# A change to a kernel

A Trainium2 kernel in raw Bass. Each change is traced through the code before it is run; then its result is given, and at the end why.

## The inputs

From the reference program:

~~~python
D_MODEL = 1024
BATCH = 1
SEQ = 256
DEPTH = 2
D_FF = 2816
RET_HEADS = 4
RET_QK_DIM = 128
RET_V_DIM = 128
RET_CHUNK = 128
MLA_HEADS = 8
MLA_NOPE = 64
MLA_ROPE = 32
MLA_V = 64
Q_LORA = 256
KV_LORA = 128
Q_BLOCK = 128
ROPE_THETA = 10000.0
EPS = 1e-6
RET_Q_W = RET_HEADS * RET_QK_DIM
RET_V_W = RET_HEADS * RET_V_DIM
IN_SPLITS = [RET_Q_W, RET_Q_W, RET_V_W, RET_V_W, Q_LORA, KV_LORA, MLA_ROPE]
IN_WIDTH = sum(IN_SPLITS)
IN_OFFSETS = list(np.cumsum(IN_SPLITS)[:-1])
MIX_WIDTH = RET_HEADS * RET_V_DIM + MLA_HEADS * MLA_V
DEPTH_2 = 1
GRID_W = 64
ATTN_HEADS = 8
ATTN_KV_HEADS = 2
GQA_GROUP = ATTN_HEADS // ATTN_KV_HEADS
HEAD_DIM = 64
ROPE_AXIS_DIM = HEAD_DIM // 2
HGRN_HEADS = 4
HGRN_DK = 128
HGRN_DV = 128
HGRN_CHUNK = 32
HGRN_SCALE = HGRN_DK ** -0.5
N_GROUPS = 4
EXPERTS_PER_GROUP = 8
N_EXPERTS = N_GROUPS * EXPERTS_PER_GROUP
TOP_K = 2
D_EXPERT = 512
ATTN_Q_W = ATTN_HEADS * HEAD_DIM
ATTN_KV_W = ATTN_KV_HEADS * HEAD_DIM
HGRN_K_W = HGRN_HEADS * HGRN_DK
def setup_inputs(seed=0):
    out = dict(first_inputs(seed))
    for name, value in second_inputs(seed + 1).items():
        if name != "x":
            out[name + "_2"] = value
    return out
def setup_inputs(seed=0):
    import zlib
    import numpy as np
    out = dict(_drawn_inputs(seed))
    spreads = {}
    factors = {'ret_head_norm': 3.318,
     'q_lat_norm': 7.483,
     'kv_lat_norm': 6.282,
     'qn_nope': 5.081,
     'qn_rope': 8.0,
     'kn_nope': 8.0,
     'kn_rope': 8.0,
     'g_mix_2': 3.902,
     'q_norm_2': 8.0,
     'k_norm_2': 8.0,
     'hgrn_norm_2': 18.97,
     'lb_fwd_2': 3.49,
     'lb_bwd_2': 3.903,
     'b_router_group_2': 30.456,
     'b_router_expert_2': 64.0,
     'g_ffn_2': 8.0,
     'w_router_group_2': 3.465,
     'w_router_expert_2': 3.402,
     'w_exp_gate_2': 3.228,
     'w_exp_up_2': 3.019,
     'w_exp_down_2': 3.013}
    for name, (base, spread) in spreads.items():
        noise = np.random.default_rng([zlib.crc32(name.encode()), seed]).standard_normal(out[name].shape)
        drawn = base * np.exp(spread * noise) if base else spread * noise
        out[name] = __import__('jax').numpy.asarray(drawn.astype(out[name].dtype))
    for name, factor in factors.items():
        out[name] = (out[name] * factor).astype(out[name].dtype)
    return out
~~~

## The kernel

This version passes the check below. Parts that the changes do not touch are left out, as marked.

~~~python
import math
from contextlib import ExitStack
import numpy as np
import concourse.bass as bass
from concourse import mybir
ACT = mybir.ActivationFunctionType
ALU = mybir.AluOpType
F32 = mybir.dt.float32
F32R = mybir.dt.float32r
I32 = mybir.dt.int32
AX = mybir.AxisListType.X
P = 128
D = 1024
S = 256
T = S // P
KC = D // P
# ... lines 17 to 21 left out
HALF = 1024
# ... lines 23 to 27 left out
QD = NOPE + ROPE
# ... lines 29 to 32 left out
GH, GD, GC = 4, 128, 32
NCH = S // GC
CPT = P // GC
BATCH_MIX2 = 10
MID_ROOTS = 6
NG, EG, NE, FE = 4, 8, 32, 512
BS = 32
Q = P // BS
MAXB = 2 * S // BS + NE
FK = FE // P
# ... lines 43 to 48 stand in the diff
    m, c = np.arange(P)[:, None, None], np.arange(S)[None, None, :]
    rel = (c - m).astype(np.float64)
    decay = np.where(rel >= 0, np.exp(np.maximum(rel, 0) * lg[None, :, None]), 0.0) * RD ** -0.5
    keep = np.where(np.arange(P)[:, None] >= np.arange(P)[None, :], 0.0, -1e30)
    mask = np.concatenate([keep, np.zeros((P, P)), keep], axis=1)
    inv = [1.0 / (np.float32(10000.0) ** (np.arange(0, d, 2, dtype=np.float32) / np.float32(d))) for d in (RD, ROPE)]
    freq = np.broadcast_to(np.concatenate(inv).astype(np.float32), (P, NF))
    ids = [np.repeat(np.arange(S // 64), 64), np.tile(np.arange(64), S // 64)]
    fr = np.float32(10000.0) ** (-np.arange(0, AD // 2, 2, dtype=np.float32) / np.float32(AD // 2))
    angle = np.concatenate([i.astype(np.float32)[:, None] * fr for i in ids], axis=1)
    axial = np.stack([np.cos(angle), np.sin(angle)]).reshape(2, T, P, AD // 2).transpose(2, 0, 1, 3)
    same = np.arange(P)[:, None] // GC == np.arange(P)[None, :] // GC
    later = np.arange(P)[None, :] >= np.arange(P)[:, None]
    reach = np.stack([same & later, same & later.T], axis=1).astype(np.int32)
    carry = np.broadcast_to((np.arange(HALF) % GC != 0).astype(np.float32), (P, HALF))
    p, k = np.arange(P)[:, None], np.arange(MAXB + 1)[None, :]
    slots = p % BS + BS * k
    ids = np.arange(NE)[None, :]
    parts = [ids - 64, BS * k, slots, BS * np.arange(1, S // BS)[None, :], ids]
    route = np.concatenate([np.broadcast_to(w, (P, w.shape[1])) for w in parts], axis=1).astype(np.float32)
    before = np.triu(np.ones((P, P)), 1)
    square = np.concatenate([before, np.ones((P, P))], axis=1).astype(np.float32)
    return {"route": np.ascontiguousarray(route), "square": square, "axial": np.ascontiguousarray(axial.astype(np.float32)), "reach": reach, "carry": np.ascontiguousarray(carry),
            "ident": np.eye(P, dtype=np.float32), "decay": decay.astype(np.float32),
            "causal": mask.astype(np.float32), "freq": np.ascontiguousarray(freq)}
TWO_PI = (6.28125, 1.9350051879882812e-3, 3.019916050561733e-7)
PI_BELOW = 3.1415925
def program(nc, a, out, stages):
    with ExitStack() as ctx:
# ... lines 78 to 83 left out
        def at(name, shape, kb, dt=F32):
            return nc.alloc_sbuf_tensor_at(name, shape, dt, offset=base + int(kb * KB))
        raw = at("raw", [P, 2, 3, 2 * HALF], 0)
        whi = at("whi", [P, SLOTS, HALF], 48, F32R)
        wlo = at("wlo", [P, SLOTS, HALF], 72, F32R)
        x = at("x", [P, T, D], 96)
        xn = at("xn", [P, T, D], 104)
        hboth = at("hboth", [P, KC, 2, S], 112, F32R)
        hhi, hlo = hboth[:, :, 0, :], hboth[:, :, 1, :]
        gain = at("gain", [P, D], 108)
# ... lines 94 to 96 left out
        gcols = at("gcols", [P, len(NORMS), KC], 207)
# ... lines 98 to 122 left out
        qkT = [at(f"qkT{o}", [P, RH, S], kb) for o, kb in enumerate((170, 104))]
# ... lines 124 to 138 left out
        state = [[at(f"state{d}{s_}", [P, GH * GD], kb + 16 * d if s_ < 6 else 172 + 2 * d)
                  for s_, kb in enumerate((128, 130, 136, 138, 140, 142, 0))] for d in range(2)]
# ... lines 141 to 143 left out
        carry = at("carry", [P, HALF], 172)
# ... lines 145 to 163 left out
        a_pT = [at(f"a_pT{j}", [P, AKV, 2 * S], kb) for j, kb in enumerate((176, 180, 184, 168))]
        gate = [at(f"gate{c}", [P, T, 512], kb) for c, kb in enumerate((160, 164, 132, 140))]
# ... lines 166 to 174 left out
        sin_m = at("sin_m", [P, T, ROPE // 2], 199.125)
        g_ret = at("g_ret", [P, RH * RD], 199.25)
        g_lat = at("g_lat", [P, LAT], 201.25)
        g_q = at("g_q", [P, ROPE], 202.75)
        g_k = at("g_k", [P, ROPE], 203.125)
        small = at("small", [P, 6, 64], 203.5)
        gate_b = at("gate_b", [P, 2, S], 150)
        up_b = at("up_b", [P, 2, S], 152)
# ... lines 183 to 189 stand in the diff
        logits = at("logits", [P, T, LOGITS], 120)
        pick = at("pick", [P, T, 2, NE], 120.5)
        both = at("both", [P, T, NE], 122)
        place = at("place", [P, T, 2, NE], 122.25)
        e8 = at("e8", [P, T, NE], 122.75)
        g4 = at("g4", [P, T, 6, NG], 123)
        x8 = at("x8", [P, T, 6, EG], 123.25)
        blocks = at("blocks", [P, 3, NE], 123.75)
        fcum = at("fcum", [P, NE + 1], 125)
        cum = at("cum", [P, NE + 1], 124.25, I32)
        one = at("one", [P, T, 12], 124.5)
        diag = at("diag", [P, 8, P], 194.75)
        y_sb = at("y_sb", [P, D // Q], 206)
        h_e = at("h_e", [P, KC, BS], 121)
        e_th = at("e_th", [P, FE // Q], 202.25)
        e_sg = at("e_sg", [P, FE // Q], 202.75)
        e_hid = at("e_hid", [P, FE // Q], 126)
        e_hidT = at("e_hidT", [P, FK, BS], 126.5)
        take = at("take", [P, T, BS], 125.75)
        logitsT = at("logitsT", [P, S], 127)
        logits_odd = at("logits_odd", [P, S], 202.25)
        hits = at("hits", [P, 2 * T, BS], 125.25)
        w_router = at("w_router", [P, KC, LOGITS], 200)
        b_router = at("b_router", [P, LOGITS], 201.25)
        route = at("route", [P, 2 * NE + 2 * (MAXB + 1) + S // BS - 1], 192.5)
# ... lines 215 to 218 left out
        rel = at("rel", [P, 2 * T, MAXB + 1], 201.4375)
# ... lines 220 to 233 left out
        consts_loaded = sem("consts_loaded")
# ... lines 235 to 354 left out
        gu_landed = [sem(f"gu_landed{e}") for e in range(RING)]
        gu_rest_landed = [sem(f"gu_rest_landed{e}") for e in range(RING)]
        gu_half_done = sem("gu_half_done")
        down_landed = [sem(f"down_landed{e}") for e in range(RING)]
# ... lines 359 to 368 left out
        ydown_done = sem("ydown_done")
# ... lines 370 to 393 left out
        def turned(i):
            return KC * i
# ... lines 396 to 415 left out
        def mid_jobs(l):
            w, uq, ukv, wo = a["w_in"], a["w_uq"], a["w_ukv"], a["w_o"]
            jobs = []
            def rows_of(c0, n):
                for k in range(2):
                    jobs.append((w[l, k * 512:(k + 1) * 512, c0:c0 + n].rearrange("(k p) n -> p k n", p=P), 2 * n))
# ... lines 422 to 429 left out
            for k in (2, 3, 0, 1):
                jobs.append((wo[l, k * S:(k + 1) * S, :].rearrange("(k p) (c n) -> p c k n", p=P, n=512), HALF))
            return jobs
        def mix2_jobs():
            w, wa, wh, wo = (a[n + "_2"] for n in ("w_in", "w_attn_branch", "w_hgrn_branch", "w_out"))
            jobs = []
            for c0, n in [(1280, 512), (1792, 512), (768, 512), (2304, 512), (0, 512), (2816, 512), (512, 256),
                          (3328, 512), (3840, 512), (4352, 512), (4864, 512)]:
                for k in range(2):
                    jobs.append((w[0, k * 512:(k + 1) * 512, c0:c0 + n].rearrange("(k p) n -> p k n", p=P), 2 * n))
            for ww in (wh, wa):
                for c in range(2):
                    jobs.append((ww[0, :, c * 512:(c + 1) * 512].rearrange("(k p) n -> p k n", p=P), HALF))
            for k in range(2):
                for c in range(2):
                    jobs.append((wo[0, k * 512:(k + 1) * 512, c * 512:(c + 1) * 512].rearrange("(k p) n -> p k n", p=P), HALF))
# ... lines 446 to 453 left out
        def landed_view(par, st, job, half):
            r = raw[:, par, job % 3, :]
            if st[0] == "ffn":
                if job < 2:
                    return r.rearrange("p (k f) -> p k f", f=2 * P)[:, :, half * P:(half + 1) * P]
                return r[:, half * HALF:(half + 1) * HALF]
# ... lines 460 to 472 left out
        def _(sp):
# ... lines 474 to 477 left out
            def load_constants():
                sp.dma_start(decay[:], a["decay"]).then_inc(consts_loaded, 16)
                sp.dma_start(causal[:], a["causal"]).then_inc(consts_loaded, 16)
            def ffn_batch(i, par, cols, wait):
                _, l, n = plan[i][0]
                wg, wu, wd = (a[f"ffn{n}_w_{w}"] for w in ("gate", "up", "down"))
                for j in range(3):
                    if wait is not None:
                        sp.wait_ge(lo_ready, wait[j])
                    if j < 2:
                        src = (wg, wu)[j][l, :, bass.ds(cols * 2 * P, 2 * P)].rearrange("(k p) f -> p k f", p=P)
                        dst = raw[:, par, j, :].rearrange("p (k f) -> p k f", f=2 * P)
                    else:
                        src = wd[l, bass.ds(cols * 2 * P, 2 * P), :].rearrange("(h p) n -> p h n", p=P)
                        dst = raw[:, par, j, :].rearrange("p (h n) -> p h n", n=D)
                    sp.dma_start(dst, src).then_inc(raw_landed[par][j], 16)
            def mid_batch(i, k, wait):
                par = (plan[i][1] + k) % 2
                for j in range(3):
                    if wait is not None:
                        sp.wait_ge(lo_ready, wait[j])
                    src, n = (mid_jobs(plan[i][0][1]) if plan[i][0][0] == "mid" else mix2_jobs())[3 * k + j]
                    dst = raw[:, par, j, 0:2 * n]
                    if len(src.shape) == 3:
                        dst = dst.rearrange("p (k n) -> p k n", n=src.shape[2])
                    if len(src.shape) == 4:
                        dst = dst.rearrange("p (c k n) -> p c k n", c=src.shape[1], n=src.shape[3])
                    sp.dma_start(dst, src).then_inc(raw_landed[par][j], 16)
            for i, (st, b, m) in enumerate(plan):
                before = [None if i == 0 else last_use(i - 1, batches(i - 1) - 2 + k) for k in range(2)]
                if st[0] == "ffn":
# ... lines 509 to 512 left out
                        load_constants()
                    with sp.Fori(0, 4) as r:
                        for k in range(2):
                            ffn_batch(i, (b + 3 + k) % 2, r * 2 + (3 + k), [w + r * 12 for w in last_use(i, k + 1)])
                else:
                    for k in range(batches(i)):
                        mid_batch(i, k, before[k] if k < 2 else last_use(i, k - 2))
# ... lines 520 to 535 stand in the diff
                st, b, m = plan[last]
# ... lines 537 to 556 stand in the diff
                piece(jobs - 6)
                sp.wait_ge(mh_ready, 2)
                sp.wait_ge(ptr_ready, 8 * kinds("mid") + 6)
                kept_part(0, kept_landed)
                piece(jobs - 5)
                sp.wait_ge(ptr_ready, 8 * kinds("mid") + 8)
# ... lines 563 to 569 stand in the diff
                gate_up_part(2, 2, 4, 5, consts_loaded)
                sp.wait_ge(yt_ready, 6)
                gate_up_part(2, 2, 1, 2, consts_loaded)
                piece(jobs - 3)
                sp.wait_ge(merged_ready, 4)
                gate_up_part(2, 2, 5, 6, gu_rest_landed[2])
                sp.wait_ge(yt_ready, 8)
                gate_up_part(2, 2, 2, 4, gu_landed[2])
                sp.wait_ge(split_used, OPEN + mid_pos(last, jobs - 3, 0) + 1)
                gate_up_part(1, 1, 0, 2, consts_loaded)
                gate_up_part(1, 1, 6, 8, consts_loaded)
                piece(jobs - 2)
                piece(jobs - 1)
# ... lines 583 to 589 stand in the diff
                sp.wait_ge(xn_ready, T)
                sp.wait_ge(logits_done, 4)
                kept_part(2, kept_landed)
                sp.wait_ge(cum_ready, 1)
                for j in range(RING):
# ... lines 595 to 611 stand in the diff
                        sp.wait_ge(x_ready, 4 * len(stages) - 2 * (T - 1 - t))
                    elif h == 0:
                        sp.wait_ge(x_ready, 4 * len(plan) + t + 1)
                    else:
                        sp.wait_ge(xn_ready, 2 * T + t + 1)
                    sp.dma_start(out[0, t * P:(t + 1) * P, h * 512:(h + 1) * 512],
                                 (xn if moe else x)[:, t, h * 512:(h + 1) * 512]).then_inc(stored, 16)
            sp.wait_ge(stored, 32 * T)
        @block.gpsimd
        def _(gp):
# ... lines 622 to 624 left out
            def rsqrt(w, y=r, c0=0):
                means[0] += 1
                gp.wait_ge(mean_ready, means[0])
                nc.gpsimd.tensor_tensor(y[:, 0:w], small[:, 1, c0:c0 + w], minus_half[:, 0:w], ALU.pow).then_inc(root_ready, 1)
# ... lines 629 to 633 left out
            for i, (st, b, m) in enumerate(plan):
                if st[0] == "mix2":
                    gp.wait_ge(x_ready, 4 * (i - 1))
                    for dst, src in [(axial[:], a["axial"]), (lb_in[:], a["lb_cols"]), (carry[:], a["carry"]), (reach[:], a["reach"]),
# ... lines 638 to 640 left out
                        gp.dma_start(dst, src).then_inc(m2_loaded, 16)
# ... lines 642 to 646 left out
                    for e in range(2):
                        weights = g_64[:, e, :].rearrange("p (o d s) -> p o d s", o=1, s=2)
                        for c, (o, k) in enumerate([(0, 0), (1, 1), (1, 0), (0, 1)]):
# ... lines 650 to 655 left out
                if st[0] == "mid":
                    if last_mid is not None:
# ... lines 658 to 662 left out
                    for dst, src in [
# ... lines 664 to 666 left out
                    ]:
                        gp.dma_start(dst, src.broadcast_to([P, dst.shape[1]])).then_inc(mgain_loaded, 16)
                    for o, name in enumerate(("qn_nope", "kn_nope")):
# ... lines 670 to 673 left out
                    for o, turn in enumerate((cos_m, sin_m)):
# ... lines 675 to 698 left out
            if moe:
                gp.wait_ge(msc_ready, MH * kinds("mid") + 8)
                for dst, src in [
# ... lines 702 to 705 left out
                ]:
                    gp.dma_start(dst, src).then_inc(tables_loaded, 16)
                gp.wait_ge(yt_ready, 4)
                gp.dma_start(gain[:], a["g_ffn_2"][0:1, :].broadcast_to([P, D])).then_inc(tables_loaded, 16)
                rsqrt(T, nr[:, 0, :])
        @block.scalar
        def _(act):
            def split_hi(st, par, value, job, half, m, slot, inc=1):
                act.wait_ge(raw_landed[par][job % 3], value)
                if not (isinstance(m, int) and m < SLOTS):
# ... lines 716 to 718 left out
            def norm_columns(i):
                if i == 0:
                    act.wait_ge(rest_loaded, 32)
                for k in range(KC):
# ... lines 723 to 732 left out
            def first_splits(i):
                st, b, m = plan[i]
                for o, (job, half) in enumerate([(0, 0), (1, 0), (0, 1), (1, 1)]):
                    split_hi(st, b % 2, batch_value(b, 0), job, half, first4(m)[o], first4(m)[o], 2 if o == 1 else 1)
            def ffn(i):
# ... lines 738 to 742 left out
                def window(c, o, r, last=False):
# ... lines 744 to 752 left out
                    for j in range(2):
                        split_hi(plan[i + 1][0] if last else st, (b + k + 1) % 2, batch_value(b + k + 1, r),
# ... lines 755 to 759 left out
                with act.Fori(0, 5) as r:
                    for o in range(4):
                        window(r * 4 + o, o, r)
                for o in (20, 21):
                    window(o, o, 0, last=True)
            def splitter(i):
                st, b, m = plan[i]
                done = [0]
                def splits(upto):
                    for o in range(done[0], upto + 1):
# ... lines 770 to 775 left out
                    done[0] = upto + 1
                return splits
            def mixer(i):
# ... lines 779 to 783 left out
                def turned_heads(o, t):
                    if o:
                        act.wait_ge(gkq_ready, 2 * z + 2)
                    for hh in range(2):
                        act.wait_ge(mtr_ready, 8 * z + 4 * o + 2 * t + hh + 1)
                        dst = (qfT, kfT)[o][0:QD, 4 * hh:4 * hh + 4, t * P:(t + 1) * P]
                        src = bank[(4, 6)[t] + hh][0:QD, :].rearrange("p (h c) -> p h c", c=P)
                        if o:
                            ins = nc.scalar.activation(dst, src, ACT.Identity, scale=gkq[0:QD, 2:3])
                        else:
                            ins = nc.scalar.activation(dst, src, ACT.Copy)
# ... lines 795 to 894 left out
            def mixer2(i):
# ... lines 896 to 899 left out
                def per_head(out, in_, scale, bias, func, d, ready):
                    for h in range(GH):
                        ins = nc.scalar.activation(out[:, h, :], in_[:, h, :], func, bias=bias[:, d, h:h + 1],
                                                   scale=scale if isinstance(scale, float) else scale[:, d, h:h + 1])
# ... lines 904 to 913 left out
                def factors(d):
# ... lines 915 to 920 left out
                    last = GC - 1 if d == 0 else 0
                    nc.scalar.activation(dec[:, d, :, :], g_l[d][:].rearrange("p h (n c) -> p h n c", c=GC)[:, :, :, last],
# ... lines 923 to 946 left out
                def high(g, k0, k1, cols, src):
                    act.wait_ge(yt_ready, g + 1)
                    nc.scalar.activation(hhi[:, k0:k1, cols], src[:].rearrange("p (k c) -> p k c", k=k1 - k0), ACT.Copy).then_inc(yhi_ready, 1)
# ... lines 950 to 1044 left out
            def experts(i):
# ... lines 1046 to 1077 left out
                total = act.value_load(cum[0:1, NE:NE + 1], min_val=NE, max_val=MAXB)
                with act.Fori(0, total) as k:
                    act.wait_ge(gu_done, k + 1)
                    nc.scalar.activation(e_th[:], bank[4][:, 0:P], ACT.Tanh, scale=0.5).then_inc(eth_ready, 1)
                    act.wait_ge(ydown_done, k + 1)
                    nc.scalar.activation(y_sb[:], bank[5][:, 0:D // Q], ACT.Copy).then_inc(y_copied, 1)
# ... lines 1084 to 1093 left out
            for i, (st, b, m) in enumerate(plan):
# ... lines 1095 to 1107 left out
        def _(dve):
# ... lines 1109 to 1120 left out
            def first_splits(i, part):
                st, b, m = plan[i]
                for o, (job, half) in list(enumerate([(0, 0), (1, 0), (0, 1), (1, 1)]))[part]:
# ... lines 1124 to 1143 left out
            def mean_eps(c0, c1, n):
                return nc.vector.tensor_scalar(small[:, 1, c0:c1], small[:, 0, c0:c1], 1.0 / n, EPS, ALU.mult, ALU.add)
            def norm_columns(i):
                if i == 0:
                    dve.wait_ge(rest_loaded, 32)
                for k in range(KC):
# ... lines 1150 to 1153 left out
            def norm_mean(i):
                dve.wait_ge(squares_ready, 2 * i + 2)
                root([mean_eps(0, T, D)])
# ... lines 1157 to 1173 left out
            def update_row(i, scale, t):
                for h in range(2):
                    result(i, t, h)
                    by = nr[:, scale, t:t + 1] if isinstance(scale, int) else scale
# ... lines 1178 to 1183 left out
            def ffn(i):
# ... lines 1185 to 1188 left out
                def window(c, o, last=False):
# ... lines 1190 to 1208 left out
                    for j in range(2):
                        split_lo(plan[i + 1][0] if last else st, (b + k + 1) % 2, j, o % 2,
# ... lines 1211 to 1214 left out
                with dve.Fori(0, 5) as r:
                    for o in range(4):
                        window(r * 4 + o, o)
                for o in (20, 21):
                    window(o, o, last=True)
                update_x(i, 1)
            def splitter(i):
                st, b, m = plan[i]
                done = [0]
                def splits(upto):
                    for o in range(done[0], upto + 1):
# ... lines 1226 to 1231 left out
                    done[0] = upto + 1
                return splits
            def sum_squares(c0, src, n):
                return nc.vector.tensor_reduce(small[:, 0, c0:c0 + n], src, AX, ALU.add)
            def mixer(i):
# ... lines 1237 to 1254 left out
                def per_head(c0, n):
                    return r[:, c0:c0 + n].rearrange("p (g o) -> p g o", o=1)
# ... lines 1257 to 1298 left out
                for t in range(T):
                    for o, (c0, c1) in enumerate([(0, S), (S, LAT)]):
                        nc.vector.scalar_tensor_tensor(latn[:, t, c0:c1], b4[:, t, c0:c1],
                                                       r[:, 2 * o + t:2 * o + t + 1], g_lat[:, c0:c1],
# ... lines 1303 to 1409 left out
            def mixer2(i):
# ... lines 1411 to 1445 left out
                def state_exponents(d):
                    last = GC - 1 if d == 0 else 0
                    dve.wait_ge(t2_ready, 3 * d + 2)
                    nc.vector.tensor_tensor(chunks(g_z[d]), column(g_l[d], last), chunks(g_z[d]), ALU.subtract).then_inc(t2_ready, 1)
                def weigh(d):
# ... lines 1451 to 1455 left out
                    for n, (h0, h1) in enumerate(halves(d)):
# ... lines 1457 to 1503 left out
                def low(g, k0, k1, cols, src):
                    dve.wait_ge(yhi_ready, g + 1)
                    nc.vector.tensor_tensor(hlo[:, k0:k1, cols], src[:].rearrange("p (k c) -> p k c", k=k1 - k0),
                                            hhi[:, k0:k1, cols].bitcast(F32), ALU.subtract).then_inc(ylo_ready, 1)
# ... lines 1508 to 1645 left out
                nc.vector.tensor_tensor(w_router[:], w_router[:], gcols[:, i + 1, :].rearrange("p (k o) -> p k o", o=1).broadcast_to([P, KC, LOGITS]),
# ... lines 1647 to 1654 left out
            def experts(i):
                low = route[:, 0:NE]
                c = NE
                first_slot = route[:, c:c + MAXB + 1]
                c += MAXB + 1
                slot_of = route[:, c:c + MAXB + 1]
                c += MAXB + 1
                c += S // BS - 1
# ... lines 1663 to 1676 left out
                root([mean_eps(0, T, D)])
# ... lines 1678 to 1691 left out
                V.memset(cum[:, 0:1].bitcast(F32), 0.0)
# ... lines 1693 to 1726 left out
                V.tensor_tensor(hits[:, 0:T, :], iota.rearrange("p (o s) -> p o s", o=1).broadcast_to([P, T, BS]),
                                before_me[:, :, 0:1].broadcast_to([P, T, BS]), ALU.is_equal).then_inc(take_step, 1)
                dve.wait_ge(take_step, 1)
                V.tensor_tensor(take[:], hits[:, 0:T, :], both[:, :, 0:1].broadcast_to([P, T, BS]), ALU.mult).then_inc(take_ready, 1)
                dve.wait_ge(counts_done, 2)
                link(V.tensor_scalar(blocks[:, 0, :], bank[7][:, 0:NE], 1.0, (BS - 1) / 2, ALU.max, ALU.add))
                link(V.tensor_scalar(blocks[:, 1, :], blocks[:, 0, :], 1.0 / BS, ROUNDER, ALU.mult, ALU.add))
                link(V.tensor_tensor_scan(fcum[:, 1:NE + 1], blocks[:, 1, :], blocks[:, 2, :], 0.0, ALU.add, ALU.subtract))
                V.tensor_copy(cum[:, 1:NE + 1], fcum[:, 1:NE + 1]).then_inc(cum_ready, 1)
                def slots_to_columns(value_):
                    dve.wait_ge(gathered, value_)
                    V.transpose(h_e[:].rearrange("p k s -> p (k s)"), bank[6][:, 0:D // Q]).then_inc(he_ready, 1)
                slots_to_columns(1)
                first_block = fcum[:, 0:NE].rearrange("p (o n) -> p o n", o=1).broadcast_to([P, T, NE])
                link(V.scalar_tensor_tensor(e8[:], first_block, float(BS), bank[5][:, 0:T * NE].rearrange("p (t n) -> p t n", t=T),
# ... lines 1742 to 1744 left out
                link(V.tensor_tensor(rel[:].rearrange("p (t e) m -> p t e m", e=2),
                                     one[:, :, 2:4].rearrange("p t (e o) -> p t e o", o=1).broadcast_to([P, T, 2, MAXB + 1]),
                                     first_slot.rearrange("p (a o m) -> p a o m", a=1, o=1).broadcast_to([P, T, 2, MAXB + 1]), ALU.subtract))
                def tokens_to_slots(kk, value_):
                    V.tensor_tensor(hits[:], iota.rearrange("p (o s) -> p o s", o=1).broadcast_to([P, 2 * T, BS]),
                                    rel[:, :, kk].broadcast_to([P, 2 * T, BS]), ALU.is_equal).then_inc(take_step, 1)
# ... lines 1751 to 1753 left out
                for v, col in enumerate((2, 3)):
# ... lines 1755 to 1757 left out
                total = dve.value_load(cum[0:1, NE:NE + 1], min_val=NE, max_val=MAXB)
                with dve.Fori(0, total) as k:
                    tokens_to_slots(bass.ds(k + 1, 1), k + 2)
# ... lines 1761 to 1769 left out
                    V.scalar_tensor_tensor(give[:], rows4[:, 0, :], slot_of[:, bass.ds(k, 1)], rows4[:, 2, :], ALU.is_equal, ALU.mult)
                    V.scalar_tensor_tensor(give2[:], rows4[:, 1, :], slot_of[:, bass.ds(k, 1)], rows4[:, 3, :],
# ... lines 1772 to 1794 left out
            for i, (st, b, m) in enumerate(plan):
# ... lines 1796 to 1814 left out
        def _(pe):
            def three(o, sh, sl, mh, ml, first, last, shared=False):
                nc.tensor.matmul(o, sh, mh, start=first, stop=False, skip_group_check=shared)
                nc.tensor.matmul(o, sh, ml, start=False, stop=False, skip_group_check=shared)
                return nc.tensor.matmul(o, sl, mh, start=False, stop=last, skip_group_check=shared)
# ... lines 1820 to 1840 left out
            def ffn(i):
# ... lines 1842 to 1847 left out
                def low_products(out_, wl, mm, used):
                    pe.wait_ge(lo_ready, mm + 1)
                    for k in range(KC):
                        ins = nc.tensor.matmul(out_[:, 0:S], wl[:, k, :], hhi[:, k, :], start=False, stop=k == KC - 1,
                                               skip_group_check=True)
                    ins.then_inc(split_used, used)
                def gate_up(o, mg, mu, sg_, su_, scale=False):
                    for e, (mm, slot) in enumerate([(mg, sg_), (mu, su_)]):
                        wh, wl = parts(slot)
                        out_ = (G_, U_)[e][o % 2]
                        if scale and e == 0:
                            row_scale(i)
                        pe.wait_ge(lo_ready, mm + 1)
                        for k in range(KC):
                            high_product(out_, wh, k)
                        low_products(out_, wl, mm, 1)
                def first_gate_up(mg, mu):
                    gate, up = ((G_[0], *parts(mg), mg, 1), (U_[0], *parts(mu), mu, 2))
                    for both in ([(gate,), (up,)] if i == 0 else [(gate, up)]):
                        for _, _, _, mm, _ in both:
                            pe.wait_ge(hi_ready, mm + 1)
                        for k in range(KC):
# ... lines 1870 to 1872 left out
                    for out_, _, wl, mm, used in (gate, up):
                        low_products(out_, wl, mm, used)
                def down(c, o, mm, slot, first, last, used=1):
                    pe.wait_ge(lo_ready, mm + 1)
                    pe.wait_ge(actlo_ready, base + c + 1)
                    wh, wl = whi[:, slot % SLOTS, :], wlo[:, slot % SLOTS, :]
                    for t in range(T):
                        for h in range(2):
                            ins = three(Y[2 * t + h][:], act_hi[:, o % 2, t * P:(t + 1) * P],
                                        act_lo[:, o % 2, t * P:(t + 1) * P],
                                        wh[:, h * 512:(h + 1) * 512], wl[:, h * 512:(h + 1) * 512], first, last)
                            if last:
                                ins.then_inc(y_ready, 1)
                    if not last:
                        ins.then_inc(split_used, used)
                f4 = first4(m)
                first_gate_up(f4[0], f4[1])
                gate_up(1, f4[2], f4[3], f4[2], f4[3], scale=True)
                def chunk(c, o, first=False):
                    down(c, o, m + 3 * c, m + 3 * o, first, False)
                    gate_up(o, m + 3 * c + 1, m + 3 * c + 2, m + 3 * o + 1, m + 3 * o + 2)
                chunk(0, 0, True)
                chunk(1, 1)
                with pe.Fori(0, 9) as r:
                    for o in range(2, 4):
                        chunk(r * 2 + o, o)
                down(20, 20, m + 60, m + 60, False, False)
                down(21, 21, m + 63, m + 63, False, True)
            def mixer(i):
                st, b, m = plan[i]
                z = kind_index(i)
                def use(ins, job, half):
                    last = (job, half) == (3 * batches(i) - 1, 1)
                    ins.then_inc(y_ready if last else split_used, 2 if (job, half) == (1, 0) else 1)
# ... lines 1907 to 1910 left out
                def linear(jobs, outs, n, part=slice(0, 4)):
                    every = [(0, 0), (1, 0), (0, 1), (1, 1)] if jobs[0] == 0 else [(j, h) for j in jobs for h in range(2)]
                    for e, (job, half) in list(enumerate(every))[part]:
# ... lines 1914 to 1963 left out
                def out_columns(job, half, sh, sl, k0, first):
                    wh, wl = split_parts(job, half, 512)
                    for kk in range(2):
                        pe.wait_ge(ymlo_ready, 4 * z + k0 + kk + 1)
                        for t in range(T):
                            c = slice(t * P, (t + 1) * P)
                            ins = three(Y[2 * t + half][:], sh[:, k0 + kk, c], sl[:, k0 + kk, c], wh[:, kk, :], wl[:, kk, :],
                                        first and kk == 0, False, True)
# ... lines 1972 to 2080 left out
            def mixer2(i):
                st, b, m = plan[i]
                def use(ins, job, half):
                    last = (job, half) == (3 * batches(i) - 1, 1)
                    ins.then_inc(y_ready if last else split_used, 2 if (job, half) == (1, 0) else 1)
# ... lines 2086 to 2091 left out
                def linear(jobs, outs, n, k0=0, part=slice(0, 4), shared=False, end=True):
                    every = halves_of(jobs)
                    for e, (job, half) in list(enumerate(every))[part]:
                        wh, wl = split_parts(job, half, n)
                        for kk in range(2):
                            k = k0 + 4 * (job - jobs[0]) + 2 * half + kk
# ... lines 2098 to 2103 left out
                def linear_columns(jobs, banks):
                    for e, (job, half) in enumerate(halves_of(jobs)):
# ... lines 2106 to 2163 left out
                def turn_heads():
                    pe.wait_ge(aqk_ready, 2)
                    for g, parts in enumerate((((4, 0), (0, 1)), ((1, 0), (2, 1)), ((3, 0),))):
# ... lines 2167 to 2252 left out
                linear((22,), [bank[6 + t][:] for t in range(T)], 512, k0=4)
                turn_weights(2)
                linear((23,), [bank[t][:] for t in range(T)], 512, k0=4, part=slice(0, 1))
                turn_weights(3)
                linear((23,), [bank[t][:] for t in range(T)], 512, k0=4, part=slice(1, 2))
# ... lines 2258 to 2277 left out
                linear((26,), (Y[0][:], Y[2][:]), 512, k0=4, end=False)
                turn_rows(merged[1], merged_ready, 3, bank[6:8])
                linear((27,), (Y[1][:], Y[3][:]), 512, k0=4, end=False)
# ... lines 2281 to 2296 left out
            def experts(i):
# ... lines 2298 to 2304 left out
                for t in range(T):
# ... lines 2306 to 2310 left out
                    for k in range(KC):
                        o = 64 * (k % 2)
                        ins = nc.tensor.matmul(bank[6 + t][o:o + LOGITS, 0:P], w_router[:, k, :], hcol[:, k, t * P:(t + 1) * P],
                                               start=k < 2, stop=k >= KC - 2, tile_position=(0, o))
# ... lines 2315 to 2325 left out
                def scatter(part, last):
                    for t, q_ in (((0, 0), (0, 2), (1, 1), (1, 3)), ((0, 1), (0, 3), (1, 0), (1, 2)))[part]:
                        rows_ = slice(BS * q_, BS * (q_ + 1))
                        ins = nc.tensor.matmul(Y[2 * t + q_ // 2][:, (q_ % 2) * S:(q_ % 2 + 1) * S], give[rows_, t * P:(t + 1) * P],
                                               y_sb[rows_, :], start=False, stop=last, tile_position=(BS * q_, 0),
                                               skip_group_check=True)
                        if last:
# ... lines 2333 to 2346 left out
                def gather():
                    for t in range(T):
                        for q_ in range(Q):
                            ins = nc.tensor.matmul(bank[6][BS * q_:BS * (q_ + 1), 0:D // Q], take[:, t, :],
                                                   xn[:, t, q_ * (D // Q):(q_ + 1) * (D // Q)], start=t == 0, stop=t == 1,
                                                   tile_position=(0, BS * q_))
# ... lines 2353 to 2358 left out
                pe.wait_ge(consts_loaded, 32 + 16 * 9)
                def scatter_and_gather(k):
                    pe.wait_ge(give_ready, k + 1)
                    pe.wait_ge(y_copied, k + 1)
                    scatter(0, False).then_inc(half_given, 1)
                    pe.wait_ge(take_ready, k + 2)
                    gather()
                    pe.wait_ge(half_given, k + 1)
                    scatter(1, False).then_inc(given, 1)
                def ring_gu(j):
# ... lines 2369 to 2375 stand in the diff
                    pe.wait_ge(*gu_has)
# ... lines 2377 to 2384 stand in the diff
                                                   start=c == 0, stop=c == KC - 1, tile_position=(0, BS * q_))
                    ins.then_inc(gu_done, 1)
                    if first:
                        pe.wait_ge(expout_ready, T + 3)
                        rows(0)
# ... lines 2390 to 2400 stand in the diff
                            pe.wait_ge(last_landed, 16)
                        for q_ in range(Q):
                            ins = nc.tensor.matmul(bank[5][BS * q_:BS * (q_ + 1), 0:D // Q], e_hidT[:, c, :],
# ... lines 2404 to 2431 stand in the diff
                scatter(0, False).then_inc(half_given, 1)
                pe.wait_ge(half_given, total + 1)
                scatter(1, True)
            pe.wait_ge(fills_ready, 1)
            ones_ = hboth[:, 0, :, :].rearrange("p e c -> p (e c)").bitcast(F32)
            keep_busy(bank[1][:, 0:S], ones_[:, 0:P], ones_[:, 0:S], 4)
            pe.wait_ge(x_loaded, 32)
            nc.tensor.transpose(bank[0][:, 0:P], ident[:], ident[:]).then_inc(split_used, OPEN)
            for i, (st, b, m) in enumerate(plan):
# ... lines 2441 to 2447 left out
def kernel(**inputs):
    import concourse.bacc as bacc
    from concourse.bass_utils import run_bass_kernel_spmd
    packed = ("w_exp_gate_2", "w_exp_up_2", "w_exp_down_2", "w_router_group_2", "w_router_expert_2")
    arrays = {k: np.ascontiguousarray(v) for k, v in inputs.items() if not k.startswith("lb_") and k not in packed}
    arrays["positions"] = np.ascontiguousarray(np.asarray(inputs["positions"])[0].reshape(T, P).T)
    bounds = np.stack([np.asarray(inputs["lb_fwd_2"]), np.asarray(inputs["lb_bwd_2"])])
# ... lines 2455 to 2462 stand in the diff
    heads = np.asarray(inputs["w_attn_branch_2"]).reshape(1, AKV, AH // AKV, AD, D)
    arrays["w_attn_branch_2"] = np.ascontiguousarray(heads.transpose(0, 2, 1, 3, 4).reshape(1, AH * AD, D))
    arrays["gcols"] = np.ascontiguousarray(norms.reshape(len(NORMS), KC, P).transpose(2, 0, 1))
    arrays.update(constants())
    nc = bacc.Bacc("TRN2", target_bir_lowering=False, num_devices=1)
    aps = {k: nc.dram_tensor(f"in_{k}", v.shape, mybir.dt.from_np(v.dtype), kind="ExternalInput").ap() for k, v in arrays.items()}
    out = nc.dram_tensor("out", (1, S, D), F32, kind="ExternalOutput").ap()
    program(nc, aps, out, STAGES)
    r = run_bass_kernel_spmd(nc, [{f"in_{k}": v for k, v in arrays.items()}], core_ids=[0])
    return r.results[0]["out"]
~~~

## The check

Each version is built for the chip and then run in the instruction-level simulator with its race detector on. The run must end, and the outputs must be finite and agree with the reference within bounds. A version can fail by a data race, a semaphore race, a deadlock, NaN or inf, wrong values, a read of memory that it has not written, or a refusal by the build. The simulator fills memory that was never written with NaN and refuses most reads of bytes that still belong to an earlier tile.

## Change 1, to the kernel above

~~~diff
--- before.py
+++ after.py
@@ -43,6 +43,7 @@
 LOGITS = NG + NE
 RING = 3
 KEPT = 3
+GU = 2 * KC * FE
 NORMS = ("ffn1_norm", "mix_norm", "ffn2_norm", "ffn1_norm", "mix_norm", "ffn2_norm", "g_mix_2", "g_ffn_2")
 def constants():
     lg = np.log(1.0 - 2.0 ** (-5.0 - np.arange(RH, dtype=np.float64)))
@@ -183,7 +184,8 @@
         gate_s = at("gate_s", [P, 2, S], 154)
         up_s = at("up_s", [P, 2, S], 156)
         expert_gu = [at(f"expert_gu{e}", [P, KC, Q, 2 * P], kb) for e, kb in enumerate((0, 48, 144))]
-        expert_dn = [at(f"expert_dn{e}", [P, FK, D], kb + 32) for e, kb in enumerate((0, 48, 144))]
+        expert_dn = [at(f"expert_dn{e}", [P, FK, D], kb + 32) for e, kb in enumerate((144, 0, 48))]
+        home = [at(f"home{e}", [P, GU + FK * D], kb) for e, kb in enumerate((0, 48, 144))]
         kept_gu = [at(f"kept_gu{n}", [P, w, Q, 2 * P], kb) for n, (w, kb) in enumerate([(2, 128), (2, 136), (2, 96), (2, 112)])]
         hcol = at("hcol", [P, KC, S], 112)
         sink = at("sink", [P, D], 194.75)
@@ -520,16 +522,19 @@
                         if i == k == 0:
                             load_constants()
             def gate_up(e, j, used):
-                src = a["exp_gu"][bass.ds(e, 1), :, :].rearrange("e p n -> p (e n)")
+                src = a["exp_w"][bass.ds(e, 1), :, 0:GU].rearrange("e p n -> p (e n)")
                 dst = expert_gu[j][:].rearrange("p k q n -> p (k q n)")
                 n = KC * Q * P
                 sp.wait_ge(gu_half_done, used)
                 sp.dma_start(dst[:, 0:n], src[:, 0:n]).then_inc(gu_landed[j], 16)
                 sp.wait_ge(gu_done, used)
                 sp.dma_start(dst[:, n:2 * n], src[:, n:2 * n]).then_inc(gu_rest_landed[j], 16)
+            def whole_expert(e, j, used):
+                sp.wait_ge(ydown_done, used)
+                sp.dma_start(home[j][:], a["exp_w"][bass.ds(e, 1), :, :].rearrange("e p n -> p (e n)")).then_inc(gu_landed[j], 16)
             def down(e, j, used):
                 sp.wait_ge(ydown_done, used)
-                src = a["exp_dn"][bass.ds(e, 1), :, :].rearrange("e p n -> p (e n)")
+                src = a["exp_w"][bass.ds(e, 1), :, GU:GU + FK * D].rearrange("e p n -> p (e n)")
                 sp.dma_start(expert_dn[j][:].rearrange("p k n -> p (k n)"), src).then_inc(down_landed[j], 16)
             if moe:
                 last = len(plan) - 1
@@ -537,20 +542,19 @@
                 def piece(job):
                     n = 3 * ((b + job // 3) % 2) + job % 3
                     sp.wait_ge(lo_ready, mid_pos(last, job, 1) + 1)
-                    t, name, o, done = (expert_gu[0], "exp_gu", n, gu_landed[0]) if n < 4 else (expert_dn[0], "exp_dn", n - 4, down_landed[0])
+                    t, e, c0, done = (expert_gu[0], 0, n * 2 * HALF, gu_landed[0]) if n < 4 else (expert_dn[1], 1, (n - 4) * 2 * HALF, down_landed[1])
                     dst = t[:].rearrange("p k q n -> p (k q n)") if n < 4 else t[:].rearrange("p k n -> p (k n)")
-                    c = slice(o * 2 * HALF, (o + 1) * 2 * HALF)
-                    sp.dma_start(dst[:, c], a[name][0, :, c]).then_inc(
-                        done if o == 0 else gu_rest_landed[0] if n == 2 else consts_loaded, 16)
+                    sp.dma_start(dst[:, c0:c0 + 2 * HALF], a["exp_w"][e, :, n * 2 * HALF:(n + 1) * 2 * HALF]).then_inc(
+                        done if c0 == 0 else gu_rest_landed[0] if n == 2 else consts_loaded, 16)
                 def down_part(e, j):
-                    src = a["exp_dn"][e:e + 1, :, :].rearrange("e p n -> p (e n)")
+                    src = a["exp_w"][e:e + 1, :, GU:GU + FK * D].rearrange("e p n -> p (e n)")
                     sp.dma_start(expert_dn[j][:].rearrange("p k n -> p (k n)"), src).then_inc(down_landed[j], 16)
                 def kept_part(n, done):
                     c = slice(n * 4 * Q * P, (n + 1) * 4 * Q * P)
-                    sp.dma_start(kept_gu[n][:].rearrange("p k q n -> p (k q n)"), a["exp_gu"][KEPT, :, c]).then_inc(done, 16)
+                    sp.dma_start(kept_gu[n][:].rearrange("p k q n -> p (k q n)"), a["exp_w"][KEPT, :, c]).then_inc(done, 16)
                 def gate_up_part(e, j, k0, k1, done):
                     c = slice(k0 * 2 * Q * P, k1 * 2 * Q * P)
-                    sp.dma_start(expert_gu[j][:, k0:k1].rearrange("p k q n -> p (k q n)"), a["exp_gu"][e, :, c]).then_inc(done, 16)
+                    sp.dma_start(expert_gu[j][:, k0:k1].rearrange("p k q n -> p (k q n)"), a["exp_w"][e, :, c]).then_inc(done, 16)
                 jobs = 3 * batches(last)
                 sp.wait_ge(yt_ready, 2)
                 gate_up_part(2, 2, 0, 1, consts_loaded)
@@ -563,7 +567,7 @@
                 sp.wait_ge(mh_ready, 4)
                 kept_part(1, kept_landed)
                 sp.wait_ge(yt_ready, 4)
-                down_part(2, 2)
+                down_part(0, 0)
                 gate_up_part(2, 2, 6, 8, consts_loaded)
                 piece(jobs - 4)
                 sp.wait_ge(merged_ready, 2)
@@ -583,7 +587,7 @@
                 sp.wait_ge(y_ready, ends_of(last + 1))
                 gate_up_part(1, 1, 2, 4, gu_landed[1])
                 gate_up_part(1, 1, 4, 6, gu_rest_landed[1])
-                down_part(1, 1)
+                down_part(2, 2)
                 sp.wait_ge(logits_done, 2)
                 kept_part(3, kept_landed)
                 sp.wait_ge(squares_ready, 2 * (last + 1) + 2)
@@ -595,17 +599,16 @@
                     used = sp.value_load(cum[0:1, j + 1:j + 2], min_val=1, max_val=MAXB)
                     gate_up(KEPT + 1 + j, j, used)
                     down(KEPT + j, j, used)
+                down(2 * RING, 0, sp.value_load(cum[0:1, KEPT + 1:KEPT + 2], min_val=1, max_val=MAXB))
                 with sp.Fori(1, NE // RING - 1) as r:
                     for j in range(RING):
-                        down(r * RING + (KEPT + j), j, sp.value_load(cum[0:1, bass.ds(r * RING + (1 + j), 1)], min_val=1, max_val=MAXB))
-                        gate_up(r * RING + (KEPT + 1 + j), j, sp.value_load(cum[0:1, bass.ds(r * RING + (2 + j), 1)], min_val=1, max_val=MAXB))
+                        whole_expert(r * RING + (KEPT + 1 + j), j, sp.value_load(cum[0:1, bass.ds(r * RING + (2 + j), 1)], min_val=1, max_val=MAXB))
                 used = sp.value_load(cum[0:1, NE - 3:NE - 2], min_val=1, max_val=MAXB)
-                down(NE - 2, 0, sp.value_load(cum[0:1, NE - 4:NE - 3], min_val=1, max_val=MAXB))
                 gate_up(NE - 1, 0, used)
                 sp.wait_ge(ydown_done, used)
                 for c0, c1, landed in ((0, FK - 1, down_landed[1]), (FK - 1, FK, last_landed)):
                     sp.dma_start(expert_dn[1][:, c0:c1, :].rearrange("p k n -> p (k n)"),
-                                 a["exp_dn"][NE - 1, :, c0 * D:c1 * D]).then_inc(landed, 16)
+                                 a["exp_w"][NE - 1, :, GU + c0 * D:GU + c1 * D]).then_inc(landed, 16)
             for t in range(T):
                 for h in range(2):
                     if not moe:
@@ -2369,7 +2372,7 @@
                     return lambda c, q_: expert_gu[j][:, c, q_, :]
                 def kept_weights(c, q_):
                     return kept_gu[c // 2][:, c % 2, q_, :]
-                def block_of(k, gu, gu_has, rest_has, j, landed, between, first=False, last=False):
+                def block_of(k, gu, gu_has, rest_has, j, landed, first=False, last=False):
                     pe.wait_ge(he_ready, k + 1)
                     if last:
                         scatter_and_gather(k)
@@ -2377,8 +2380,6 @@
                     for c in range(KC):
                         if c == KC // 2:
                             ins.then_inc(gu_half_done, 1)
-                            if between:
-                                scatter_and_gather(k)
                             pe.wait_ge(*rest_has)
                         for q_ in range(Q):
                             ins = nc.tensor.matmul(bank[4][BS * q_:BS * (q_ + 1), 0:2 * P], h_e[:, c, :], gu(c, q_),
@@ -2390,11 +2391,12 @@
                         pe.wait_ge(diag_ready, 1)
                         pe.wait_ge(rows_ready, 1)
                         rows(1)
-                    if not between and not last:
+                    if not last:
                         scatter_and_gather(k)
                     if first:
                         pe.wait_ge(rows_ready, 2)
-                    pe.wait_ge(down_landed[j], landed)
+                    if landed is not None:
+                        pe.wait_ge(down_landed[j], landed)
                     pe.wait_ge(ehid_ready, k + 1)
                     for c in range(FK):
                         if last and c == FK - 1:
@@ -2404,28 +2406,30 @@
                                                    expert_dn[j][:, c, q_ * (D // Q):(q_ + 1) * (D // Q)],
                                                    start=c == 0, stop=c == FK - 1, tile_position=(0, BS * q_))
                     ins.then_inc(ydown_done, 1)
-                def expert(e, gu_fill, dn_fill, between=False, first=False, last=False):
+                def expert(e, gu_fill, dn_fill, first=False, last=False):
                     if gu_fill is None:
                         of = (kept_weights, (kept_landed, len(kept_gu) * 16), (kept_landed, len(kept_gu) * 16))
                     else:
                         g, n = gu_fill
-                        of = (ring_gu(g), (gu_landed[g], n * 16), (gu_rest_landed[g], n * 16))
+                        e_late = not isinstance(e, int) or e > KEPT
+                        of = (ring_gu(g), (gu_landed[g], n * 16), (gu_rest_landed[g], (3 if last else 2 if e_late else 1) * 16))
                     lo = pe.value_load(cum[0:1, bass.ds(e, 1)], min_val=0, max_val=MAXB)
                     hi = pe.value_load(cum[0:1, bass.ds(e + 1, 1)], min_val=1, max_val=MAXB)
                     with pe.Fori(lo, hi) as k:
-                        block_of(k, *of, dn_fill[0], dn_fill[1] * 16, between, first, last)
+                        block_of(k, *of, dn_fill[0], None if dn_fill[1] is None else dn_fill[1] * 16, first, last)
                 pe.wait_ge(cum_ready, 1)
                 for j in range(RING):
                     expert(j, (j, 1), (j, 1), first=j == 0)
                 expert(KEPT, None, (0, 2))
-                with pe.Fori(0, NE // RING - 2) as r:
+                for j in range(RING):
+                    expert(KEPT + 1 + j, (j, 2), ((j + 1) % RING, 2 + (j + 1) // RING))
+                with pe.Fori(1, NE // RING - 2) as r:
                     for j in range(RING):
-                        expert(r * RING + (KEPT + 1 + j), (j, r + 2), ((j + 1) % RING, r + (2 + (j + 1) // RING)))
+                        expert(r * RING + (KEPT + 1 + j), (j, r + 2), ((j + 1) % RING, None))
                 n = NE // RING
-                expert(NE - 4, (0, n), (1, n))
-                expert(NE - 3, (1, n), (2, n))
-                expert(NE - 2, (2, n), (0, n + 1), between=True)
-                expert(NE - 1, (0, n + 1), (1, n + 1), last=True)
+                for j in range(RING):
+                    expert(NE - 4 + j, (j, n), ((j + 1) % RING, None))
+                expert(NE - 1, (0, n + 1), (1, 3), last=True)
                 total = pe.value_load(cum[0:1, NE:NE + 1], min_val=NE, max_val=MAXB)
                 pe.wait_ge(give_ready, total + 1)
                 pe.wait_ge(y_copied, total + 1)
@@ -2455,8 +2459,8 @@
     arrays["lb_cols"] = np.ascontiguousarray(bounds.reshape(2, 2, GH, GD).transpose(3, 0, 1, 2))
     gate, up, down, group, expert = (np.asarray(inputs[k])[0] for k in packed)
     gu = np.stack([w.reshape(NE, Q, KC, BS, Q, P).transpose(0, 1, 3, 2, 4, 5) for w in (gate, up)], axis=5)
-    arrays["exp_gu"] = np.ascontiguousarray(gu.reshape(NE, P, 2 * KC * FE))
-    arrays["exp_dn"] = np.ascontiguousarray(down.reshape(NE, Q, FK, BS, D).transpose(0, 1, 3, 2, 4).reshape(NE, P, FK * D))
+    arrays["exp_w"] = np.concatenate([gu.reshape(NE, P, 2 * KC * FE),
+                                      down.reshape(NE, Q, FK, BS, D).transpose(0, 1, 3, 2, 4).reshape(NE, P, FK * D)], axis=2)
     router = np.concatenate([group, expert], axis=1)
     arrays["router"] = np.ascontiguousarray(router.reshape(KC, P, LOGITS).transpose(1, 0, 2))
     norms = np.stack([np.asarray(inputs[n])[i // 3 if i < 6 else 0] for i, n in enumerate(NORMS)])
~~~

### Trace

1. Hunks in order.
- `GU = 2 * KC * FE` = 8192 floats, 32 KiB per partition.
- `expert_dn` moves from 32/80/176 KiB to 176/32/80. New `home[j]`, 12288 floats (48 KiB), at 0/48/144.
- `gate_up`, `down`, `piece`, `down_part`, `kept_part`, `gate_up_part` read the joined `exp_w`. New `whole_expert` loads `home[j]` on `gu_landed[j]`.
- `piece` for n ≥ 4 now loads expert 1 into `expert_dn[1]`. `down_part(2,2)` becomes `(0,0)`, and `(1,1)` becomes `(2,2)`.
- SP adds `down(6, 0, cum[4])`, the loop uses `whole_expert`, and `down(NE-2, ...)` goes.
- PE drops `between`, makes the `down_landed` wait optional, changes the `gu_rest_landed` counts, and peels experts 4 to 6.
- Host concatenates gu and down on axis 2.

2. Layout. `home[0]` covers 0–48: `expert_gu[0]` 0–32 and 32–48, now `expert_dn[1]`. `home[1]` covers 48–96: `expert_gu[1]` and `expert_dn[2]` at 80. `home[2]` covers 144–192: `expert_gu[2]` and `expert_dn[0]` at 176. So `home[j]` is gu[j] followed by dn[(j+1)%3], and PE's `(j + 1) % RING` picks that down buffer. No new bytes are claimed. Each `whole_expert` DMA has 128 rows of 48 KiB, fp32 to fp32 from SP, with no cast.

3. Names. `whole_expert` writes under `home`, and PE reads under `expert_gu` and `expert_dn`. All are placed by `alloc_sbuf_tensor_at` on the same bytes. `expert_gu` and `expert_dn` are first written under their own names, by the prologue (`piece`, `gate_up_part`, `down_part`), before any expert reads them. The Trainium skill does not say how the simulator treats such aliases, so only the ordering can be tested.

4. Prologue addresses. Does any early load land on a region still in use?
- `piece` n = 4, 5 writes `expert_dn[1]` columns 0–2048 and 2048–4096, at 32–48 KiB as before. The source is `exp_w[1]` columns 8192–12288, expert 1's down. For n < 4, `c0 = n*2048` and `c0 == 0` matches the old `o == 0`.
- `down_part(0, 0)` writes 176–192 after `yt_ready` 4, as the old `down_part(2, 2)` did.
- `down_part(2, 2)` writes 80–96 after the `y_ready` wait, as before.
Every address keeps its guard, and dn[j] holds expert j. `down_landed[1]` counts the n = 4 piece, while n = 5 goes to `consts_loaded`, which PE waits on at `32 + 16 * 9` before any expert.

5. First refills on SP, `used = cum[j+1]`. `gate_up(4+j, j)` and `down(3+j, j)` wait until expert j's blocks are done: experts 4, 5, 6 go into gu0, gu1, gu2, and 3, 4, 5 into dn0, dn1, dn2. `down(6, 0, cum[4])` waits for expert 3, which is dn0's reader via `expert(KEPT, None, (0, 2))`. Counts afterwards, in units of 16: `gu_landed` 2,2,2; `gu_rest_landed` 2,2,2; `down_landed` 3,2,2.

6. PE experts 4 to 6. Expert 4: gu0 at 2, rest 2 (`e > KEPT`), dn1 at 2, holding expert 4. Expert 5: gu1, dn2 at 2, holding expert 5. Expert 6: gu2, dn0 at `2 + 3//3` = 3, holding expert 6. Experts 0 to 2 get rest count 1. Can `down_landed[0]` reach 32 through two DMAs in flight? The third is issued after `ydown_done ≥ cum[4]`, which follows PE's wait for 32, so only one is in flight.

7. SP loop, `Fori(1, 9)`, r = 1..8, expert 3r+4+j, wait `ydown_done ≥ cum[3r+2+j]`, the end of expert 3r+1+j.
- r=1: expert 7 into home0 after expert 4 (gu0, dn1); 8 into home1 after 5; 9 into home2 after 6 (gu2, dn0).
- r=4, j=1: expert 17 after expert 14, which is r=3, j=1 and also used home1.
- r=8: experts 28, 29, 30 after 25, 26, 27.
The previous reader of both halves is always the expert three back. Is its gate/up read covered too? The increment rides on the last down matmul, and the Trainium skill's "TensorE: Matmul & The Clock Gate" states that matmuls start and end in program order. That expert's `bank[4]` matmuls finish earlier.

8. Earlier DMA against the whole load. `down(4, 1)` wrote 32–48, and `whole_expert(7, 0)` overwrites it. PE waited `down_landed[1] ≥ 32` before the matmuls that raise `ydown_done` to `cum[5]`. The same chain through `gu_landed` and `gu_rest_landed` at 32 orders the two `gate_up` halves.

9. PE loop, `Fori(1, 8)`, r = 1..7, experts 7..27, wait `gu_landed[j] ≥ (r+2)*16`. SP's trip r brings the count to 2+r: 3 at r=1, 9 at r=7. The tail has n = 10 for experts 28 to 30, and SP's r=8 gives 10. The down read has `landed` None. The Trainium skill's "DMA: Bandwidth & Descriptors" says the full 16 means all data of that DMA landed, and warns against two in-flight DMAs on one semaphore. is replaced by: The next load on `gu_landed[j]` waits for this expert's end (for expert 28, for `gu_half_done ≥ cum[29]`), so the gu wait covers the down half exactly. The rest wait of 32 is already met. `e` is a register there, so `not isinstance(e, int)` short-circuits.

10. Does that stale rest wait become ambiguous when SP raises `gu_rest_landed[0]` to 48? `used = cum[29]`. The rest DMA follows `gu_done ≥ cum[29]`, which comes from expert 28's last block, after its wait for 32. Experts 29 and 30 use indices 1 and 2. The increment is ordered after every wait on 32.

11. Last expert. `gate_up(31, 0)` writes gu0's first half after `gu_half_done ≥ cum[29]` and the second after `gu_done`. PE waits for 11 and 3, and SP delivers 11 and 3. dn1 is rewritten after `ydown_done ≥ cum[29]`; its reader is expert 28, per step 7. `down_landed[1]` counts the prologue, `down(4,1)` and this load, 3 in all, as `(1, 3)` asks. `last_landed` is unchanged. Expert 30's down arrived in home2 at 176, replacing the removed `down(NE-2)`.

12. Removed `between`. Expert 30 now calls `scatter_and_gather(k)` after `gu_done`, still once per block, with its four waits intact. In that position `give_ready` k+1 and `y_copied` k+1 cannot depend on block k's down matmuls, or the 30 other non-last experts would stop there. The DVE lines 1761–1769 and 1772–1794 are left out.

13. Deadlock on SP. The waits rise monotonically: cum[1..3], cum[4], cum[5]..cum[28], cum[29]. Expert e ≥ 7 needs only a load gated on e−3, and expert 6's down is gated on expert 3. `ALU.max` with 1.0 gives each expert at least one block, so every gu wait runs and no cycle forms.

14. Weighing. Counts, addresses and expert-to-buffer mapping agree in every trip. The riskiest new access is the down matmul reading `expert_dn[(j+1)%3]` with no wait of its own, from bytes written as `home[j]`. It is closed by `pe.wait_ge(*gu_has)` on `gu_landed[j]`, and the overwrite is closed by `sp.wait_ge(ydown_done, used)`. The treatment of the alias remains the open risk. A pass is expected.

Verdict before the run: it passes the check (chance of passing: 80 in 100).

### Result

The version read memory that it had not written, or went out of bounds.

~~~text
RuntimeError: Attempt to read data for sbuf tensor expert_gu0_175 (id: 132) accessed memory that's potentially conflicting with
  - home0_181 (line 86, 
~~~

## Trying a fix

The message, cut after "line 86,", refuses a read through `expert_gu0_175` (id 132) because its bytes conflict with `home0_181`, both placed at 0 KiB. Step 3 raised the alias but counted only the prologue's writes. From SP's trip r=1, `whole_expert` writes expert 7 as `home[0]`; PE's expert 7 then reads through `ring_gu(0)` as `expert_gu[0]`. The semaphores order this, but the bytes belong to another tensor. The added `home` allocation and its load set it off. The down matmul has the same slip: `home[0]`, `home[1]`, `home[2]` cover `expert_dn[1]`, `expert_dn[2]`, `expert_dn[0]`. The repair must give every writer and reader one tensor. Making both lists views of `home` keeps the single 48 KiB load; splitting that load would undo the change's purpose.

~~~diff
--- before.py
+++ after.py
@@ -184,7 +184,7 @@
         gate_s = at("gate_s", [P, 2, S], 154)
         up_s = at("up_s", [P, 2, S], 156)
-        expert_gu = [at(f"expert_gu{e}", [P, KC, Q, 2 * P], kb) for e, kb in enumerate((0, 48, 144))]
-        expert_dn = [at(f"expert_dn{e}", [P, FK, D], kb + 32) for e, kb in enumerate((144, 0, 48))]
         home = [at(f"home{e}", [P, GU + FK * D], kb) for e, kb in enumerate((0, 48, 144))]
+        expert_gu = [home[e][:, 0:GU].rearrange("p (k q n) -> p k q n", k=KC, q=Q) for e in range(RING)]
+        expert_dn = [home[e - 1][:, GU:GU + FK * D].rearrange("p (k n) -> p k n", n=D) for e in range(RING)]
         kept_gu = [at(f"kept_gu{n}", [P, w, Q, 2 * P], kb) for n, (w, kb) in enumerate([(2, 128), (2, 136), (2, 96), (2, 112)])]
         hcol = at("hcol", [P, KC, S], 112)
@@ -524,5 +524,5 @@
             def gate_up(e, j, used):
                 src = a["exp_w"][bass.ds(e, 1), :, 0:GU].rearrange("e p n -> p (e n)")
-                dst = expert_gu[j][:].rearrange("p k q n -> p (k q n)")
+                dst = home[j]
                 n = KC * Q * P
                 sp.wait_ge(gu_half_done, used)
@@ -536,5 +536,5 @@
                 sp.wait_ge(ydown_done, used)
                 src = a["exp_w"][bass.ds(e, 1), :, GU:GU + FK * D].rearrange("e p n -> p (e n)")
-                sp.dma_start(expert_dn[j][:].rearrange("p k n -> p (k n)"), src).then_inc(down_landed[j], 16)
+                sp.dma_start(home[j - 1][:, GU:GU + FK * D], src).then_inc(down_landed[j], 16)
             if moe:
                 last = len(plan) - 1
@@ -543,11 +543,11 @@
                     n = 3 * ((b + job // 3) % 2) + job % 3
                     sp.wait_ge(lo_ready, mid_pos(last, job, 1) + 1)
-                    t, e, c0, done = (expert_gu[0], 0, n * 2 * HALF, gu_landed[0]) if n < 4 else (expert_dn[1], 1, (n - 4) * 2 * HALF, down_landed[1])
-                    dst = t[:].rearrange("p k q n -> p (k q n)") if n < 4 else t[:].rearrange("p k n -> p (k n)")
-                    sp.dma_start(dst[:, c0:c0 + 2 * HALF], a["exp_w"][e, :, n * 2 * HALF:(n + 1) * 2 * HALF]).then_inc(
-                        done if c0 == 0 else gu_rest_landed[0] if n == 2 else consts_loaded, 16)
+                    e, done = (0, gu_landed[0]) if n < 4 else (1, down_landed[1])
+                    c = slice(n * 2 * HALF, (n + 1) * 2 * HALF)
+                    sp.dma_start(home[0][:, c], a["exp_w"][e, :, c]).then_inc(
+                        done if n % 4 == 0 else gu_rest_landed[0] if n == 2 else consts_loaded, 16)
                 def down_part(e, j):
                     src = a["exp_w"][e:e + 1, :, GU:GU + FK * D].rearrange("e p n -> p (e n)")
-                    sp.dma_start(expert_dn[j][:].rearrange("p k n -> p (k n)"), src).then_inc(down_landed[j], 16)
+                    sp.dma_start(home[j - 1][:, GU:GU + FK * D], src).then_inc(down_landed[j], 16)
                 def kept_part(n, done):
                     c = slice(n * 4 * Q * P, (n + 1) * 4 * Q * P)
@@ -555,5 +555,5 @@
                 def gate_up_part(e, j, k0, k1, done):
                     c = slice(k0 * 2 * Q * P, k1 * 2 * Q * P)
-                    sp.dma_start(expert_gu[j][:, k0:k1].rearrange("p k q n -> p (k q n)"), a["exp_w"][e, :, c]).then_inc(done, 16)
+                    sp.dma_start(home[j][:, c], a["exp_w"][e, :, c]).then_inc(done, 16)
                 jobs = 3 * batches(last)
                 sp.wait_ge(yt_ready, 2)
@@ -608,5 +608,5 @@
                 sp.wait_ge(ydown_done, used)
                 for c0, c1, landed in ((0, FK - 1, down_landed[1]), (FK - 1, FK, last_landed)):
-                    sp.dma_start(expert_dn[1][:, c0:c1, :].rearrange("p k n -> p (k n)"),
+                    sp.dma_start(home[0][:, GU + c0 * D:GU + c1 * D],
                                  a["exp_w"][NE - 1, :, GU + c0 * D:GU + c1 * D]).then_inc(landed, 16)
             for t in range(T):
~~~

Every expert load and matmul operand now names `home`, so no ring read meets bytes held by another ring tensor. Addresses, counts and waits stay: `home[j - 1]` gives 176, 32 and 80 KiB for the down buffers. The prologue now writes a wider tensor piece by piece while older tensors still hold its other bytes; the old pieces over `raw` already relied on that. A left-out use of the old tensors, or a race hidden so far, remains possible. Chance of passing: 84 in 100.

The patched version passed the check.

The run confirms that ring reads through views of `home` pass the check; the patched version was not run on a chip. Addresses, loads and waits are unchanged, so the patch only quiets the check, and it gives up no overlap. No run tested the `expert_dn` views alone. The forecast's "Every expert load and matmul operand now names `home`" is false: `kept_part` and expert 3's gate/up matmuls use `kept_gu`, and `h_e` and `e_hidT` are operands too.

## Why change 1 failed

The rule comes from the stated check: the simulator refuses most reads of bytes that still belong to an earlier tile, here another tensor placed on the same bytes.

In the kernel before the change, the printed ring loads, `piece`, `gate_up`, `down` and the part loads, wrote `expert_gu` and `expert_dn` themselves, the tensors that PE reads. Writing under the reader's name is what protected these reads.

By the code only the checker objects: the bytes hold expert 7's weights, and the semaphore waits order both the load and the read (not run on a chip).

The trace in hindsight. Step 3 saw the alias and set it aside with "so only the ordering can be tested". The printed check does bear on it: the simulator "refuses most reads of bytes that still belong to an earlier tile."

The step also leaned on the buffers being "first written under their own names, by the prologue". It assumed that one early write under a name keeps that name readable. The question was the last writer before each read. For experts 0 to 6 and for expert 31 that writer uses `expert_gu`, `kept_gu` or `expert_dn`. For experts 7 to 30 it is `sp.dma_start(home[j][:], ...)`, and nothing rewrites under the reader's name in between.

Step 14 called the alias "the open risk" and still forecast a pass, though the mismatch occurs on every schedule. Steps 7 and 9, which order the whole loads and their reads, hold on recount, and the patched version keeps those waits.

To carry over. When a change adds an `at(...)` tensor over bytes that another tensor already names, find the last writer before every read, in later loop trips too, and check that it writes under the tensor being read. A correct semaphore wait does not satisfy the simulator's ownership check; views of one tensor do.
